# A change to a kernel

A Trainium2 kernel in Tile. Each change is traced through the code before it is run; then its result is given, and at the end why.

## The inputs

From the reference program:

~~~python
D_MODEL = 1024
BATCH = 1
SEQ = 1024
DEPTH = 1
DEC_BATCH = 1
DEC_SEQ = 32
PAST_LEN = 256
CHUNK = 64
HEAD_DIM = 64
H_MLSTM = 4
H_FOX = 8
G_GMLP = 4
D_MLSTM = H_MLSTM * HEAD_DIM
D_FOX = H_FOX * HEAD_DIM
D_GMLP = G_GMLP * HEAD_DIM
D_MIX = D_MLSTM + D_FOX + D_GMLP
MLP_CHUNK = 128
Q_BLOCK = 128
D_FF = ((8 * D_MODEL + 3 * 256 - 1) // (3 * 256)) * 256
IN_SIZES = (D_MLSTM, D_MLSTM, D_MLSTM, D_MLSTM, H_MLSTM, H_MLSTM, D_FOX, D_FOX, D_FOX, H_FOX, D_GMLP, D_GMLP)
N_IN = 4 * D_MLSTM + 2 * H_MLSTM + 3 * D_FOX + H_FOX + 2 * D_GMLP
ALPHA = (2 * DEPTH) ** 0.25
BETA = (8 * DEPTH) ** -0.25
LN_EPS = 1e-5
HN_EPS = 1e-6
FOX_SCALE = HEAD_DIM ** -0.5
kernel_name = "hybrid_mlstm_fox_gmlp_stream_step"
_drawn_inputs = setup_inputs
def setup_inputs(seed: int = 0) -> dict:
    key = jax.random.key(seed)
    ks = jax.random.split(key, 40)
    cnt = [0]
    def nk():
        cnt[0] += 1
        return ks[cnt[0] - 1]
    def nrm(shape, s=1.0):
        return s * jax.random.normal(nk(), shape, jnp.float32)
    def uni(shape, lo, hi):
        return jax.random.uniform(nk(), shape, jnp.float32, lo, hi)
    return {
        'x_prompt': nrm((BATCH, SEQ, D_MODEL)),
        'x_sample': nrm((DEC_BATCH, DEC_SEQ, D_MODEL)),
        'cache_fox_k': nrm((DEPTH, DEC_BATCH, PAST_LEN, H_FOX, HEAD_DIM)),
        'cache_fox_v': nrm((DEPTH, DEC_BATCH, PAST_LEN, H_FOX, HEAD_DIM)),
        'cache_fox_logf': jax.nn.log_sigmoid(3.5 + nrm((DEPTH, DEC_BATCH, PAST_LEN, H_FOX))),
        'state_mlstm_C': nrm((DEPTH, DEC_BATCH, H_MLSTM, HEAD_DIM, HEAD_DIM), 0.5),
        'state_mlstm_n': nrm((DEPTH, DEC_BATCH, H_MLSTM, HEAD_DIM), 0.5),
        'state_mlstm_m': nrm((DEPTH, DEC_BATCH, H_MLSTM)),
        'c_prompt': nrm((BATCH, D_MODEL)),
        'c_sample': nrm((DEC_BATCH, D_MODEL)),
        'w_ada': nrm((DEPTH, D_MODEL, 6 * D_MODEL), 0.5 * D_MODEL ** -0.5),
        'b_ada': nrm((DEPTH, 6 * D_MODEL), 0.05),
        'w_in': nrm((DEPTH, D_MODEL, N_IN), D_MODEL ** -0.5),
        'b_mlstm_i': nrm((DEPTH, H_MLSTM), 0.1),
        'b_mlstm_f': uni((DEPTH, H_MLSTM), 3.0, 6.0),
        'mlstm_norm_g': 1.0 + nrm((DEPTH, D_MLSTM), 0.05),
        'b_fox_f': uni((DEPTH, H_FOX), 2.0, 5.0),
        'gmlp_ln_g': 1.0 + nrm((DEPTH, D_GMLP), 0.05),
        'gmlp_ln_b': nrm((DEPTH, D_GMLP), 0.05),
        'gmlp_ws': nrm((DEPTH, G_GMLP, MLP_CHUNK, MLP_CHUNK), MLP_CHUNK ** -0.5),
        'gmlp_bs': 1.0 + nrm((DEPTH, G_GMLP, MLP_CHUNK), 0.1),
        'w_o': nrm((DEPTH, D_MIX, D_MODEL), BETA * D_MIX ** -0.5),
        'ln1_g': 1.0 + nrm((DEPTH, D_MODEL), 0.05),
        'ln1_b': nrm((DEPTH, D_MODEL), 0.05),
        'w_gate': nrm((DEPTH, D_MODEL, D_FF), D_MODEL ** -0.5),
        'w_up': nrm((DEPTH, D_MODEL, D_FF), D_MODEL ** -0.5),
        'w_down': nrm((DEPTH, D_FF, D_MODEL), BETA * D_FF ** -0.5),
        'ln2_g': 1.0 + nrm((DEPTH, D_MODEL), 0.05),
        'ln2_b': nrm((DEPTH, D_MODEL), 0.05),
    }
def setup_inputs(seed=0):
    import zlib
    import numpy as np
    out = dict(_drawn_inputs(seed))
    spreads = {}
    factors = {'cache_fox_logf': 31.829, 'mlstm_norm_g': 8.0, 'gmlp_bs': 3.118}
    for name, (base, spread) in spreads.items():
        noise = np.random.default_rng([zlib.crc32(name.encode()), seed]).standard_normal(out[name].shape)
        drawn = base * np.exp(spread * noise) if base else spread * noise
        out[name] = __import__('jax').numpy.asarray(drawn.astype(out[name].dtype))
    for name, factor in factors.items():
        out[name] = (out[name] * factor).astype(out[name].dtype)
    return out
~~~

## The kernel

This version passes the check below. Parts that the changes do not touch are left out, as marked.

~~~python
from contextlib import ExitStack
import concourse.bass as bass
import concourse.tile as tile
from concourse import mybir
from concourse.masks import make_causal_mask, make_identity, make_upper_triangular
F32 = mybir.dt.float32
F32R = mybir.dt.float32r
AF = mybir.ActivationFunctionType
ALU = mybir.AluOpType
AX = mybir.AxisListType
PSUM = bass.MemoryType.PSUM
DRAM = bass.MemoryType.DRAM
P = 128
D = 1024
KT = 8
S = 1024
T = 1056
NS = 32
PAST = 256
GO = (0, 512)
GN = (512, 544)
QD = 2
MM = (((0, 256), (256, 512)), ((0, 272), (272, 544)))
LN = MM
WIDE = ((0, 512),)
GROUPS = ((0, 3), (3, 3), (6, 4), (10, 4), (14, 4), (18, 4))
WOB = 5
UPF = 0
LWE = 1
NB = (3, 2, 2)
PRE = 5
EB = 4
T1 = (0, 0, 0, 2)
XB, AB = (3, 6)
HPA = 200
MLB = (1, 2, 3, 4, 5)
RESE = "pp"
ORDER = "q0 q1 f0 a g a f1 q2 S k1p g q3 f2 a f3 q4 a v s f4 q5 f5 a q6 o m0 m1 a m2 f6 m3 a q7 f7 G a"
FP = (0, 0)
RAW = 4
WAKE = (10, 11)
WB = 4
FF = 22
SJ = 3
TS = 1
ALPHA = 2.0 ** 0.25
LN_EPS = 1e-5
HN_EPS = 1e-6
NEG = -1e30
def weave(*parts):
    parts = list(parts)
    while parts:
        for p in list(parts):
            if next(p, parts) is parts:
                parts.remove(p)
def f(ap):
    return ap.bitcast(F32)
class Kernel:
    def __init__(self, ctx, tc, d):
        self.ctx, self.tc, self.nc, self.d = ctx, tc, tc.nc, d
        self.n = 0
        self.phase = "start"
    def pool(self, name, bufs=1, ctx=None, **kw):
        if "space" not in kw:
            kw["reuse_waits"] = "tile"
        return (ctx or self.ctx).enter_context(self.tc.tile_pool(name=name, bufs=bufs, **kw))
    def t(self, pool, shape, dt=F32, tag=None, bufs=None):
        self.n += 1
        kw = {} if bufs is None else {"bufs": bufs}
        return pool.tile(shape, dt, tag=tag, name=f"{self.phase}_{tag}_{self.n}", **kw)
    def load(self, out, in_):
        self.lastload = self.nc.sync.dma_start(out, in_)
        return self.lastload
    def store(self, out, in_, eng=None):
        return (eng or self.nc.sync).dma_start(out, in_)
    def traced(self, part):
        n = len(self.nc.cur_bb.bb.instructions)
        next(part)
        return self.nc.cur_bb.bb.instructions[n:]
    def tie(self, ins, target, engines):
        for i in ins:
            if i.engine in engines and "DMA" not in type(i).__name__ and "Dma" not in type(i).__name__:
                self.tc.add_manual_dep(i, target.ins.name, mybir.DependencyInfo(
                    mybir.DependencyClass.NoSync, mybir.DependencyReason.SCHED_ONLY), reason="order")
# ... lines 85 to 102 left out
    def gemm(self, ps, w, cols, xh, xl, start=True, stop=True):
        nc = self.nc
        n = len(w)
        for k in range(n):
            hi, lo = w[k][0][:, cols], w[k][1][:, cols]
            nc.tensor.matmul(ps, hi, xh(k), start=start and k == 0, stop=False)
            nc.tensor.matmul(ps, hi, xl(k), start=False, stop=False)
            self.lastmm = nc.tensor.matmul(ps, lo, xh(k), start=False, stop=stop and k == n - 1)
    def constants(self):
        nc, d = self.nc, self.d
# ... lines 113 to 153 left out
    def ada(self, units, pool, tag, bufs, ppool, ptag):
        self.phase = "ada"
        for _ in self.ada_parts(units, [self.ada_load(u, pool, tag, bufs) for u in units], ppool, ptag):
            pass
    def ada_load(self, u, pool, tag, bufs):
        raws = []
        for half in range(2):
            raws.append(self.t(pool, [P, 1024 if tag == "late" else 1056], F32, tag, bufs)[:, :1024])
            self.load(raws[half], self.d["w_ada"][u, :, half * 1024:(half + 1) * 1024])
        return raws
    def ada_parts(self, units, raws, ppool, ptag):
        self.phase = "ada"
        nc = self.nc
        n = len(units)
        ps = self.t(ppool, [P, 512], F32, ptag)
        steps = [(i, half) for half in ((0, 1) if units[0] < 8 else (1, 0)) for i in range(n)[::1 if half else -1]]
# ... lines 170 to 176 left out
        nc.scalar.copy(a, ps[:, :256])
        yield
        self.phase = "ada"
        pt = ps[:, 256:512]
# ... lines 181 to 186 left out
    def ada_end(self, u, po):
        for half in range(2):
            self.nc.vector.tensor_scalar(self.mod[:, u, half, :], po[:, half, :],
                                         self.colp[:, 2 * u + half:2 * u + half + 1],
                                         1.0 if half == 1 or u >= 16 else 0.0, ALU.add, ALU.add)
        if u >= 16:
            self.nc.vector.tensor_scalar(self.mod[:, u], self.mod[:, u], 1.0 / ALPHA, None, ALU.mult)
    def modcol(self, what, k):
        u, half = {"sh1": (k, 0), "sc1": (k, 1), "sh2": (8 + k, 0), "sc2": (8 + k, 1),
                   "g1": (16 + k // 2, k % 2), "g2": (20 + k // 2, k % 2)}[what]
        return [self.mod[:, u, half, j:j + 1] for j in range(2)]
    def parts(self, c, lo, hi):
        if c == 0 or hi <= 512:
            return ((lo, hi, 0),)
        return ((lo, 512, 0), (512, hi, 1)) if lo < 512 else ((lo, hi, 1),)
    def h1_mod(self, k, x, cuts=1):
        nc = self.nc
        sh, sc = self.modcol("sh1", k), self.modcol("sc1", k)
        h = self.t(self.p0, [P, T], F32, "h", 2)
        for i in range(cuts):
            s = slice(i * S // cuts, (i + 1) * S // cuts)
            nc.vector.tensor_scalar(h[:, s], x[:, s], sc[0], sh[0], ALU.mult, ALU.add)
        nc.vector.tensor_scalar(h[:, S:], x[:, S:], sc[1], sh[1], ALU.mult, ALU.add)
        return h
    def h1_split(self, k, h):
        nc = self.nc
        for g in range(2):
            hi, lo = self.h1t[g]
            src = h[:, GO[g]:GO[g] + GN[g]]
            nc.scalar.copy(hi[:, k, :], src)
            nc.vector.tensor_tensor(lo[:, k, :], src, f(hi[:, k, :]), ALU.subtract)
        nc.scalar.copy(self.hs[:, k], h[:, S:])
    def h1parts(self, o, n):
        g = o // 512
        o -= GO[g]
        return [lambda k, x=x: x[:, k, o:o + n] for x in self.h1t[g]]
    def ranges(self, groups):
        return [(GO[g] + a, b - a) for g in groups for a, b in MM[g]]
    def fm_unit(self, src, evac, groups=(0, 1), eng=None):
        self.phase = "fm"
        w = self.weights(src, KT, P, eng)
        for o, n in self.ranges(groups):
            ps = self.t(self.pg, [P, 512], F32, "g")
            self.gemm(ps[:, :n], w, slice(0, P), *self.h1parts(o, n))
            evac(o, n, ps[:, :n])
    def pinned(self, first, *engines):
        for e in engines:
            chain = [i for i in self.nc.cur_bb.bb.instructions[first:] if i.engine == e]
            for a, b in zip(chain, chain[1:]):
                self.tc.add_manual_dep(b, a.name, mybir.DependencyInfo(
                    mybir.DependencyClass.NoSync, mybir.DependencyReason.SCHED_ONLY), reason="pinned")
    def fm_first(self, src):
        nc = self.nc
        N = 384
        eng = mybir.EngineType
        first = len(nc.cur_bb.bb.instructions)
        parts = [(m, o) for o in (0, 512) for m in range(3)]
        banks = [self.t(p, [P, 512], F32, x) for p, x in
                 ((self.pg, "g"), (self.pg, "g"), (self.pg, "g"), (self.pss, "s"), (self.pss, "s"), (self.po, "o"))]
        araw, xs, raw, ada, halves, w = {}, {}, {}, {}, [], {}
        def wake(n):
            for _ in range(n):
                nc.tensor.matmul(banks[5][:, :P], self.onesm, self.onesm, start=True, stop=True)
        def loads(k, a):
            if k < KT:
                xs[k] = self.t(self.p0, [P, T], F32, "x", XB)
                self.lastx = self.load(xs[k], self.d["xT"][k])
                if k % 2 == 0:
                    raw[k] = self.t(self.wp, [P, 1024], F32, "raw", RAW)[:, :2 * N]
                    self.load(raw[k], src[:, k * N:(k + 2) * N])
            if a < KT:
                araw[a] = self.ada_load(a, self.p0, "araw", AB)
        def unit(k):
            ada[k] = self.ada_parts((k,), (araw[k],), self.pt, "t")
            next(ada[k])
        def split(k):
            hi, lo = (self.t(self.wp, [P, 1024], F32R, x, WB)[:, :2 * N] for x in ("whi", "wlo"))
            nc.scalar.copy(hi, raw[k])
            return hi, lo, lambda: nc.vector.tensor_tensor(lo, raw[k], f(hi), ALU.subtract)
        def product(k, i, n):
            (m, o), ps = parts[i], banks[i]
            hi, lo = (y[:, k % 2 * N + m * P:k % 2 * N + m * P + P] for y in w[k - k % 2])
            xh, xl = (x(k) for x in self.h1parts(o, 512))
            if n != 1:
                nc.tensor.matmul(ps, hi, xh, start=k == 0, stop=False)
            if n != 0:
                nc.tensor.matmul(ps, hi, xl, start=False, stop=False)
                nc.tensor.matmul(ps, lo, xh, start=False, stop=k == KT - 1)
        def sample(k):
            ps = self.t(self.pt, [P, 512], F32, "t")
            for q in range(4):
                c = k - 3 + q
                nc.tensor.matmul(ps[32 * q:32 * q + 32, :N], self.hs[:, c, :],
                                 raw[c - c % 2][:, c % 2 * N:c % 2 * N + N], start=True, stop=True)
            return ps
# ... lines 282 to 286 left out
        unit(0)
        next(ada[0], None)
        wake(WAKE[1])
        *w[0], lower = split(0)
# ... lines 291 to 340 left out
        self.phase = "tm"
# ... lines 342 to 357 left out
    def sample_tile(self, w, ncol, evac):
        nc = self.nc
        ps = self.t(self.pg, [P, 512], F32, "g")
        n = ncol // 4
        for k in range(KT - 1, -1, -1):
            for q in range(4):
                nc.tensor.matmul(ps[32 * q:32 * q + 32, :n], self.hs[:, k, :], w[k][:, n * q:n * q + n],
                                 start=k == KT - 1, stop=k == 0)
        r = self.t(self.sm, [P, 512], F32, "gms", 1)[:NS][:, :ncol]
        for q in range(4):
            nc.scalar.copy(r[:, n * q:n * q + n], ps[32 * q:32 * q + 32, :n])
        evac(8, r, NS, *([ps] if ncol == 512 else []))
# ... lines 370 to 390 left out
    def evac_raw(self, dst):
        nc = self.nc
        def evac(tt, ps, n, bank=None):
            if tt < 8:
                raw = self.t(self.sm, [P, 256], F32, "traw", 2)
                nc.scalar.copy(raw, ps[:, :256])
                self.store(dst[:, tt, :], raw)
            else:
                self.store(dst[:n, tt, :], ps[:n, :256])
        return evac
    def rstd(self, out, var, eps, sp, tag, bufs=1):
        nc = self.nc
        nc.scalar.activation(out, var, AF.Ln, bias=eps)
        nc.scalar.activation(out, out, AF.Exp, scale=-0.5)
        v = self.t(sp, list(out.shape), F32, tag, bufs)
        nc.vector.scalar_tensor_tensor(v, var, eps, out, ALU.add, ALU.mult)
        nc.vector.scalar_tensor_tensor(v, v, -0.5, out, ALU.mult, ALU.mult)
        nc.vector.scalar_tensor_tensor(out, v, 1.5, out, ALU.add, ALU.mult)
    def evac_qk(self, h, act=False):
        nc = self.nc
        def evac(o, n, ps):
# ... lines 412 to 429 left out
    def decay(self, out, h, rows, tiles):
        j0, j1 = tiles
        self.load(f(out).rearrange("p (j q) -> p j q", q=P),
                  self.dfs.rearrange("(j h) r q -> h r j q", h=8)[h, rows, j0:j1])
    def head_tiles(self, h, nq, nk):
        b = self.foxbufs
        t = lambda shape, tag, bufs: self.t(self.mx, shape, F32R, tag, bufs)
        return (t([P, nk], "k1", b[0]), t([68, nk], "k2", b[2]), t([P, nq], "qp", b[1]), t([68, nq], "q2", b[1]),
                t([P, nk // P, P], "v", b[3]))
# ... lines 439 to 441 left out
        self.phase = "head"
# ... lines 443 to 467 left out
    def evac_mqk(self, i, scale):
        nc = self.nc
        def evac(o, n, ps):
            r = self.t(self.sq, [P, 272], F32, "qkr", 2)
            nc.scalar.activation(r[:, :n], ps, AF.Copy, scale=scale)
            self.store(self.dmqk[:, i, o:o + n], r[:, :n])
        return evac
    def gates(self):
        self.phase = "gates"
# ... lines 477 to 480 left out
        def small(p, *dims):
            n = 1
            for x in dims:
                n *= x
            y = few[:p, at[0]:at[0] + n]
            at[0] += n
            return y.rearrange("p (a b) -> p a b", a=dims[0]) if len(dims) > 1 else y
        R = 36
# ... lines 489 to 562 left out
        self.phase = "gates"
# ... lines 564 to 568 left out
        A = scan[1][:, 64:]
        E = small(R, 2)
# ... lines 571 to 574 left out
        EI = small(R, 2, 9)
# ... lines 576 to 607 left out
    def mlstm_states(self):
        nc, d = self.nc, self.d
        self.C = self.t(self.cst, [P, 2, 130], F32, "C")
        self.Cs = self.t(self.cst, [P, 2, 130], F32, "Cs")
        nc.gpsimd.memset(self.C, 0.0)
        self.load(self.Cs, d["state_C"])
        self.d0c = self.t(self.cst, [P, 2, 9], F32, "d0c")
        for i in range(2):
            src = self.dd0.rearrange("(a two) j -> two a j", two=2)[i]
            self.load(self.d0c[64 * i:64 * i + 64], src.partition_broadcast(64))
    def mlstm(self, j):
        self.phase = "mlstm"
        nc, mx = self.nc, self.mx
        L = P if j < 8 else NS
        C = self.C if j < 8 else self.Cs
# ... lines 623 to 644 left out
        self.phase = "mlstm"
# ... lines 646 to 650 left out
        st = self.t(self.pss, [P, 512], F32, "s")
# ... lines 652 to 656 left out
        self.phase = "mlstm"
# ... lines 658 to 664 left out
        self.phase = "mlstm"
# ... lines 666 to 679 left out
        self.phase = "mlstm"
# ... lines 681 to 695 left out
        self.phase = "mlstm"
# ... lines 697 to 717 left out
        self.phase = "mlstm"
        self.to_mix(hm.rearrange("p h e -> p (h e)"), j, L, 0, mx)
    def to_mix(self, x, j, L, k0, pool, bank=None):
        nc = self.nc
        ps = bank or self.t(self.pt, [P, 512], F32, "t")
        for i in range(2):
            nc.tensor.transpose(ps[:, i * P:i * P + L], x[:L, i * P:(i + 1) * P], self.ident[:L, :L])
        s = self.t(pool, [P, 2, P], F32, "mtot", 1)
        nc.scalar.copy(s[:, :, :L], ps[:, :256].rearrange("p (i q) -> p i q", i=2)[:, :, :L])
        c = min(j // 4, 1)
        o = j * P - GO[c]
        self.store(self.dmix[c][:, k0:k0 + 2, o:o + L], s[:, :, :L])
# ... lines 730 to 737 left out
        x, (st, mv, r) = self.gx, self.gst
# ... lines 739 to 773 left out
        self.phase = "fox"
# ... lines 775 to 871 left out
    def sample_decay(self):
        self.phase = "foxd"
# ... lines 874 to 883 left out
        F, M = (t([72, N], x, 1)[64:72] for x in ("mw", "mb"))
# ... lines 885 to 890 left out
    def fox_sample(self):
        self.phase = "foxs"
        nc, d = self.nc, self.d
        t = lambda shape, tag, bufs=1, dt=F32: self.t(self.mx, shape, dt, tag, bufs)
        N = PAST + NS
# ... lines 896 to 905 left out
        for g in range(2):
# ... lines 907 to 943 left out
            for a in range(2):
                self.store(self.dmix[1][64 * a:64 * a + 64, 2 + 2 * g:4 + 2 * g, 512:544], res[:, :, a], nc.scalar)
    def ln_begin(self, eng, pivot=True, sum=True):
        t = lambda tag: self.t(self.pn, [P, 544], F32, tag, 2)
        return {"zs": t("zs"), "qs": t("qs"), "pv": t("pv"), "eng": eng, "pivot": pivot, "sum": sum,
                "order": range(KT), "late": (), "rest": [], "off": {}, "bank": (self.pt, "t"), "last": None}
    def ln_pivot(self, st, z, sl):
        nc = self.nc
        n = sl.stop - sl.start
        pool, tag = st["bank"]
        ps = self.t(pool, [P, 512], F32, tag)
        nc.tensor.matmul(ps[:, :n], self.onesm, z[:, sl], start=True, stop=True)
        if st["sum"]:
            st["off"][sl.start] = ps[:, :n]
            self.ln_off(st, z, sl)
            return
        nc.scalar.activation(st["pv"][:, sl], ps[:, :n], AF.Copy, scale=float(D // P))
        nc.vector.tensor_tensor(z[:, sl], z[:, sl], st["pv"][:, sl], ALU.subtract)
    def ln_off(self, st, z, sl):
        self.nc.vector.scalar_tensor_tensor(z[:, sl], st["off"][sl.start], -float(D // P), z[:, sl], ALU.mult, ALU.add)
    def ln_sum(self, st, z, m, sl):
        nc = self.nc
        o = st["order"]
        if m == o[0]:
            nc.scalar.activation(st["qs"][:, sl], z[:, m, sl], AF.Square)
            return
        if st["last"] and m != o[7]:
            sq = self.t((self.pg, self.pu)[m % 2], [P, 512], F32, self.utag[m % 2])[:, :sl.stop - sl.start]
        else:
            sq = self.t(self.p2, [P, 272], F32, "tmp", 4)[:, :sl.stop - sl.start]
        nc.scalar.activation(sq, z[:, m, sl], AF.Square)
        add = lambda: nc.vector.tensor_tensor(st["qs"][:, sl], st["qs"][:, sl], sq, ALU.add)
        if st["last"]:
            with self.tc.issue_after(self.lastz.ins):
                st["last"].pop()()
            st["last"].append(add if m != o[7] else None)
            add = lambda: None
        if m in st["late"]:
            st["rest"].append((z[:, m, sl], sq))
            return
        st["eng"].tensor_tensor(st["zs"][:, sl], z[:, o[0], sl] if m == o[1] else st["zs"][:, sl],
                              z[:, m, sl], ALU.add)
        add()
    def ln_means(self, st, sl):
        out = []
        for i, x in enumerate(("zs", "qs")):
            p = self.t(self.pt, [P, 512], F32, "t")[:, :sl.stop - sl.start]
            parts = [st[x][:, sl]] + [y[i] for y in st["rest"]]
            for n, y in enumerate(parts):
                self.nc.tensor.matmul(p, self.onesm, y, start=n == 0, stop=n == len(parts) - 1)
            out.append(p)
        st["rest"] = []
        return out
    def ln_rstd(self, r, v, out=None):
        nc = self.nc
        out = r if out is None else out
        nc.scalar.activation(r, v, AF.Ln)
        nc.scalar.activation(r, r, AF.Exp, scale=-0.5)
        nc.vector.scalar_tensor_tensor(v, v, -0.5, r, ALU.mult, ALU.mult)
        nc.vector.tensor_tensor(v, v, r, ALU.mult)
        return nc.vector.scalar_tensor_tensor(out, v, 1.5, r, ALU.add, ALU.mult)
    def ln_stats(self, st, sl):
        nc = self.nc
        pm, pq = self.ln_means(st, sl)
        v = self.t(self.p2, [P, 272], F32, "tmp", 4)[:, :sl.stop - sl.start]
        nc.scalar.activation(v, pm, AF.Square)
        nc.vector.scalar_tensor_tensor(v, pq, self.epsa, v, ALU.add, ALU.subtract)
        r, e = st["pv"][:, sl], st["qs"][:, sl]
        self.ln_rstd(r, v)
        nc.vector.scalar_tensor_tensor(e, pm, -1.0, r, ALU.mult, ALU.mult)
        return r, e
    def wide_tiles(self):
        return [self.t(self.ph, [P, KT * 544], F32R, x, 1)[:, :KT * 512].rearrange("p (k n) -> p k n", k=KT)
                for x in ("ah", "al")]
    KORDER = ((2, 3, 4, 6, 7, 5, 0, 1), (6, 7, 0, 1, 2, 3, 4, 5))
    def operand(self, c, pool):
        if c == 0:
            if 0 not in self.hh:
                self.hh[0], self.hl[0] = ({0: x, 256: x[:, :, 256:]} for x in self.wide_tiles())
            return
        new = lambda tag, n: self.t(pool, [P, KT * 272], F32R, tag, 1)[:, :KT * n].rearrange("p (k n) -> p k n", k=KT)
        self.hh[c], self.hl[c] = ({a: new(f"{x}{a}", b - a) for a, b in MM[c]} for x in ("ah", "al"))
    def wo_mix(self, c, ks):
        self.phase = f"wo{c}"
        nc = self.nc
        if c == 0:
# ... lines 1030 to 1034 left out
            return
        for a, b in MM[c]:
            for k in ks:
                r = self.t(self.p2, [P, 272], F32, "tmp", 4)[:, :b - a]
# ... lines 1039 to 1042 left out
    def wo_res(self, a, b, k):
        self.load(self.z[0][:, k:k + 2, a:b], self.d["xT"][k:k + 2, :, a:b].rearrange("k p n -> p k n"))
    def wo(self, c, st, cuts, eng, res=None):
        self.phase = f"wo{c}"
# ... lines 1047 to 1067 left out
    def wo_range(self, st, a, b, order, kept, pool):
# ... lines 1069 to 1071 left out
        for m in order:
            self.phase = "wo0"
            if a == 0 and m % 2 == 0:
                self.wo_res(a, b, m)
            w = kept.get(m) or self.weights(self.d["w_o"][m], KT, P, None, pool if 3 <= m < 6 else None)
            if a == 0 and m in (5, 7):
                with self.tc.issue_after(self.lastload.ins):
                    for k in ((2, 6), (4, 0))[m // 7]:
                        self.wo_res(*MM[0][1], k)
            kept[m] = w
            ps = self.t(self.pg, [P, 512], F32, "g")
            self.gemm(ps[:, :b - a], [w[k] for k in ko], slice(0, P), lambda i: hh[:, ko[i], :b - a],
                      lambda i: hl[:, ko[i], :b - a])
            self.sublayer_end(0, self.z[0], m, ps, "g1", st, a, b)
            yield
    def sublayer_end(self, c, z, m, ps, gate, st, a, b):
        sl = slice(a, b)
        pivot = st and st["pivot"]
        less = lambda: self.nc.gpsimd.tensor_tensor(z[:, m, sl], z[:, m, sl], st["pv"][:, sl], ALU.subtract)
        first = st and m == st["order"][0]
        if pivot and not first and st["sum"]:
            self.ln_off(st, z[:, m], sl)
        g = self.modcol(gate, m)
        for x, y, i in self.parts(c, a, b):
            self.lastz = self.nc.vector.scalar_tensor_tensor(z[:, m, x:y], ps[:, x - a:y - a], g[i], z[:, m, x:y],
                                                             ALU.mult, ALU.add)
        if pivot and not first and not st["sum"]:
            less()
        if pivot and first:
            self.ln_pivot(st, z[:, m], sl)
        if st and st["sum"]:
            self.ln_sum(st, z, m, sl)
    def ln1(self, c, st, a, b):
        self.phase = f"lna{c}"
        nc, z, hh, hl, sl = self.nc, self.z[c], self.hh[c][a], self.hl[c][a], slice(a, b)
        r, e = self.ln_stats(st, sl)
        if c == 0:
            yield from self.ln1_pairs(z, hh, hl, sl, r, e)
            return
        for k in range(KT):
            yield
            self.phase = f"lna{c}"
            zk = z[:, k, sl]
            nc.vector.tensor_tensor(zk, zk, r, ALU.mult)
            (nc.gpsimd if c and k % 4 == 1 else nc.vector).tensor_tensor(zk, zk, e, ALU.add)
            h = self.t(self.p2, [P, 272], F32, "tmp", 4)[:, :b - a]
            for x, y, i in self.parts(c, a, b):
# ... lines 1119 to 1124 left out
    def ln1_pairs(self, z, hh, hl, sl, r, e):
# ... lines 1126 to 1128 left out
        for k in range(0, KT, 2):
            yield
            self.phase = "lna0"
            zk = z[:, k:k + 2, sl]
            with self.tc.issue_after(last.ins) if last else ExitStack():
                nc.vector.tensor_tensor(zk, zk, two(r), ALU.mult)
            last = nc.vector.tensor_tensor(zk, zk, two(e), ALU.add)
# ... lines 1136 to 1141 left out
    def ln1_res(self, c):
        self.phase = f"lna{c}"
        for a, b in MM[c]:
            for k in range(KT):
                zk = self.z[c][:, k, a:b]
                if RESE[c] == "p":
                    self.nc.gpsimd.tensor_scalar(zk, zk, self.colp[:, 48 + k:49 + k], self.colp[:, 56 + k:57 + k],
                                                 ALU.mult, ALU.add)
                else:
                    self.nc.scalar.activation(zk, zk, AF.Identity, bias=self.colp[:, 56 + k:57 + k],
                                              scale=self.colp[:, 48 + k:49 + k])
    def ln_consts(self):
        nc = self.nc
        self.lng = self.t(self.cst, [P, KT, 2], F32, "lng")
        self.lnb = self.t(self.cst, [P, KT, 2], F32, "lnb")
        for i in range(2):
            nc.vector.tensor_tensor(self.lng[:, :, i], self.colp[:, 48:56], self.mod[:, 8:16, 1, i], ALU.mult)
            nc.vector.tensor_tensor(self.lnb[:, :, i], self.colp[:, 56:64], self.mod[:, 8:16, 1, i], ALU.mult)
            nc.vector.tensor_tensor(self.lnb[:, :, i], self.lnb[:, :, i], self.mod[:, 8:16, 0, i], ALU.add)
    def up_weights(self, j):
        return [self.weights(self.d["w_gu"][j][:, i * 1024:(i + 1) * 1024], KT, P) for i in range(2)]
    def up(self, c, j, act, pool, cuts, w=None):
        self.phase = f"up{c}"
        nc, hh, hl = self.nc, self.hh[c], self.hl[c]
        ah, al = act[j] = [self.t(pool, [P, GN[c]], F32R, x, 5) for x in ("acth", "actl")]
        w = w or self.up_weights(j)
        for a, b in cuts:
            ps = []
            for i in range(2):
                p = self.t((self.pg, self.pu)[i], [P, 512], F32, self.utag[i])[:, :b - a]
                self.gemm(p, w[i], slice(0, P), lambda k: hh[a][:, k, :b - a], lambda k: hl[a][:, k, :b - a])
                if c == 0 and (j, i) in ((0, 1), (1, 0)) and b == 512:
                    eng = mybir.EngineType
                    self.tie(self.tied[j], self.lastmm, (eng.PE, eng.Activation, eng.DVE))
                ps.append(p)
                if i == 0:
                    yield
                    self.phase = f"up{c}"
            if a == cuts[0][0]:
                sil = self.t(self.p2, [P, 544], F32, "sil", 2)
            s = sil[:, a:b]
            nc.scalar.activation(s, ps[0], AF.Exp, scale=-1.0)
            nc.scalar.activation(s, s, AF.Ln, bias=self.one)
            nc.scalar.activation(s, s, AF.Exp, scale=-1.0)
            nc.vector.tensor_tensor(s, ps[0], s, ALU.mult)
            nc.vector.tensor_tensor(s, ps[1], s, ALU.mult)
            nc.scalar.copy(ah[:, a:b], s)
            self.lastact = nc.vector.tensor_tensor(al[:, a:b], s, f(ah[:, a:b]), ALU.subtract)
            yield
            self.phase = f"up{c}"
    def sums(self):
        i = self.nsum
        self.nsum += 1
        blocks = lambda j: self.d["w_gu"][j].rearrange("p (b n) -> p b n", b=4)
        if i < FF:
            with self.tc.issue_after(self.lastload.ins):
                self.store(self.dp[i], blocks(i)[:, 2:3].to_broadcast([P, 2, 512]))
        if SJ <= i - 1 < FF:
            self.nc.gpsimd.dma_start(self.dp[i - 1], blocks(i - 1)[:, 0:4:3], accum_op=ALU.add)
    def sup_operand(self, ks):
# ... lines 1202 to 1207 left out
        def load(k):
            self.phase = "sup"
            x, y = ((self.t(self.px, [P, 544], F32, z, 1) for z in ("c", "uv")) if k % 2 else
                    (f(self.t(self.px, [P, 544], F32R, z, 1)) for z in ("w2h", "w2l")))
            self.load(x, self.dh[:, k])
            self.load(y, self.dh[:, k + 4])
            return x, y
        loaded = {k: load(k) for k in ks[:2]}
        yield
        for k in ks:
            self.phase = "sup"
# ... lines 1219 to 1226 left out
            if k + 2 in ks:
                loaded[k + 2] = load(k + 2)
            yield
    def sup(self, j, act, pool):
        self.phase = "sup"
        nc = self.nc
        tt = nc.vector.tensor_tensor
        hh, hl, T = self.hh[1], self.hl[1], self.T
        ah, al = act[j] = [self.t(pool, [P, GN[1]], F32R, x, 5) for x in ("acth", "actl")]
        raw = [self.t(self.wp, [P, 1024], F32, "raw", RAW)[:, :1024] for _ in range(2)]
        raw.append(self.t(self.px, [P, 544], F32, "w2", 1)[:, :512])
        self.load(raw[0], self.d["w_gu"][j][:, :1024])
        self.load(raw[1], self.dp[j].rearrange("p b n -> p (b n)"))
        self.load(raw[2], self.d["w_gu"][j][:, 1536:])
        lo, hi = slice(0, 512), slice(512, 1024)
        def split(h, l, x):
            nc.scalar.copy(h, x)
            tt(l, x, f(h), ALU.subtract)
            return [(h[:, k * P:k * P + P], l[:, k * P:k * P + P]) for k in range(x.shape[1] // P)]
        big = lambda x: split(*(self.t(self.wp, [P, 1024], F32R, y, WB)[:, :1024] for y in ("whi", "wlo")), x)
        w1 = big(raw[0])
        tt(raw[0][:, lo], raw[0][:, lo], raw[1][:, hi], ALU.add)
        tt(raw[0][:, hi], raw[0][:, hi], raw[0][:, lo], ALU.add)
        w3 = big(raw[0])
        w4 = big(raw[1])
        w2 = split(*(self.t(self.px, [P, 544], F32R, x, 1)[:, :512] for x in ("w2h", "w2l")), raw[2])
        own = lambda t, k0: (lambda k: hh[t][:, k0 + k], lambda k: hl[t][:, k0 + k])
        com = lambda i: tuple(lambda k, t=t: t[:, k, 272 * (i % 2):272 * (i % 2) + 272] for t in T[i // 2])
        n = [0]
        def prod(w, x):
            n[0] += 1
            ps = self.t((self.pg, self.pu)[n[0] % 2], [P, 512], F32, self.utag[n[0] % 2])[:, :272]
            self.gemm(ps, w, slice(0, P), *x)
            return ps
        a, b = slice(0, 272), slice(272, 544)
        u1 = self.t(self.p2, [P, 272], F32, "tmp", 4)
        x = self.t(self.p2, [P, 544], F32, "sil", 2)
        uv = self.t(self.px, [P, 544], F32, "uv", 1)
        c = self.t(self.px, [P, 544], F32, "c", 1)
        nc.scalar.copy(u1, prod(w1[:4], own(0, 0)))
        tt(x[:, a], prod(w1[4:], own(0, 4)), u1, ALU.add)
        tt(uv[:, a], u1, prod(w3[:4], com(0)), ALU.subtract)
        tt(uv[:, b], prod(w4[4:], com(1)), uv[:, a], ALU.add)
        tt(x[:, b], prod(w3[4:], own(272, 4)), uv[:, b], ALU.add)
        s = self.t(self.p2, [P, 544], F32, "sil", 2)
        nc.scalar.activation(s, x, AF.Exp, scale=-1.0)
        nc.scalar.activation(s, s, AF.Ln, bias=self.one)
        nc.scalar.activation(s, s, AF.Exp, scale=-1.0)
        tt(s, x, s, ALU.mult)
        two = lambda y: y.rearrange("p (t n) -> p t n", t=2)
        tt(two(c), prod(w4[:4], com(3)).unsqueeze(1).to_broadcast([P, 2, 272]), two(uv), ALU.add)
        tt(c[:, a], prod(w2, com(2)), c[:, a], ALU.add)
        nc.vector.scalar_tensor_tensor(c, c, -1.0, s, ALU.mult, ALU.mult)
        nc.scalar.copy(ah, c)
        self.lastact = tt(al, c, f(ah), ALU.subtract)
    def last_weights(self, dst, units):
        nc = self.nc
        j0, nj = GROUPS[-1]
        w = nj * 256
        out = {}
        for i, (hi, lo) in zip(units, dst):
            raw = self.t(self.wp, [P, 1024], F32, "raw", RAW)
            self.load(raw[:, :w], self.d["w_dn"][i][:, j0 * 256:(j0 + nj) * 256])
            nc.scalar.copy(hi, raw[:, :w])
            (nc.gpsimd if LWE else nc.vector).tensor_tensor(lo, raw[:, :w], f(hi), ALU.subtract)
            out[i] = [(hi[:, k * 256:(k + 1) * 256], lo[:, k * 256:(k + 1) * 256]) for k in range(nj)]
        return out
    def down(self, c, g, act, cuts, st=None, kept=None, turns=iter(())):
        j0, nj = GROUPS[g]
        for m in st["order"] if st else range(KT):
            self.phase = f"dn{c}"
            if kept:
                w = kept[m // 2]
            elif m % 2 == 0:
                w = self.weights(self.d["w_dn"][m // 2][:, j0 * 256:(j0 + nj) * 256], nj, 256)
            for a, b in cuts:
                p = self.t((self.pg, self.pu)[m % 2], [P, 512], F32, self.utag[m % 2])
                self.gemm(p[:, :b - a], w, slice(m % 2 * P, m % 2 * P + P), lambda k: act[j0 + k][0][:, a:b],
                          lambda k: act[j0 + k][1][:, a:b])
                self.sublayer_end(c, self.z[c], m, p, "g2", st, a, b)
            next(turns, None)
    def ln2(self, c, st, a, b, aff, late=False):
        self.phase = f"lnb{c}"
        nc, z, sl = self.nc, self.z[c], slice(a, b)
        eng = {"p": nc.gpsimd, "v": nc.vector}
        pm, pq = self.ln_means(st, sl)
        mean = st["zs"][:, sl]
        v = self.t(self.p2, [P, 272], F32, "tmp", 4)[:, :b - a]
        nc.scalar.activation(v, pm, AF.Square)
        nc.scalar.copy(mean, pm)
        first = nc.vector.scalar_tensor_tensor(v, pq, self.epsa, v, ALU.add, ALU.subtract)
        r = st["pv"][:, sl]
        less = lambda k: nc.vector.tensor_tensor(z[:, k, sl], z[:, k, sl], mean, ALU.subtract)
        scale = self.ln_rstd(r, v)
        if late:
            with self.tc.issue_after(first.ins):
                for k in range(3):
                    less(k)
        yield
        for k in range(KT):
            self.phase = f"lnb{c}"
            zk = z[:, k, sl]
            g, o = self.colp[:, 64 + k:65 + k], self.colp[:, 72 + k:73 + k]
            if not late:
                less(k)
            elif k >= 3:
                with self.tc.issue_after(scaled.ins):
                    less(k)
            scaled = nc.vector.tensor_tensor(zk, zk, r, ALU.mult)
            if aff[k] == "a":
                nc.scalar.activation(zk, zk, AF.Identity, bias=o, scale=g)
            else:
                eng[aff[k]].tensor_scalar(zk, zk, g, o, ALU.mult, ALU.add)
            k0 = k - k % 2
            if k % 2:
                nc.sync.dma_start(
                    self.d["o_yT"][k0:k + 1, :, GO[c] + a:GO[c] + b].rearrange("k p n -> p k n"), z[:, k0:k + 1, sl])
            yield
    def ln2_half(self, st, a, b):
        self.phase = "lnb1"
# ... lines 1347 to 1356 left out
        scaled = self.ln_rstd(r0, v, r)
        with self.tc.issue_after(first.ins):
            for k in range(3):
                less(k)
        yield
        for k in range(KT):
            self.phase = "lnb1"
            if k >= 3:
                with self.tc.issue_after(scaled.ins):
                    less(k)
            scaled = nc.vector.tensor_tensor(z[:, k, sl], z[:, k, sl], r, ALU.mult)
            self.ln2_end(k, a, b, nc.sync)
            yield
    def ln2_end(self, k, a, b, eng, vector=False):
        nc, z = self.nc, self.z[1]
        zk = z[:, k, a:b]
        g, o = self.colp[:, 64 + k:65 + k], self.colp[:, 72 + k:73 + k]
        if vector:
            nc.vector.tensor_scalar(zk, zk, g, o, ALU.mult, ALU.add)
        else:
            nc.scalar.activation(zk, zk, AF.Identity, bias=o, scale=g)
        k0 = k if k >= 6 else k - 1
        if k % 2 or k == 6:
            eng.dma_start(self.d["o_yT"][k0:k + 1, :, GO[1] + a:GO[1] + b].rearrange("k p n -> p k n"), z[:, k0:k + 1, a:b])
    def ln2_last(self, st, a, b):
        self.phase = "lnb1"
# ... lines 1383 to 1385 left out
        for p, parts in ((pm, [st["zs"][:, sl]] + [x for x, _ in st["rest"]]), (pq, [st["qs"][:, sl], st["rest"][-1][1]])):
            for i, y in enumerate(parts):
                nc.tensor.matmul(p, self.onesm, y, start=i == 0, stop=i == len(parts) - 1)
        v, r = bank(self.pg, "g"), bank(self.pg, "g")
        s = self.t(self.p2, [P, 272], F32, "tmp", 4)[:, :n]
# ... lines 1391 to 1398 left out
        nc.scalar.activation(r0, r0, AF.Exp, scale=-0.5)
        with self.tc.issue_after(first.ins):
            last = less(2)
        for k in range(3, KT):
            nc.gpsimd.tensor_tensor(z[:, k, sl], z[:, k, sl], mean, ALU.subtract)
        with self.tc.issue_after(last.ins):
            nc.vector.scalar_tensor_tensor(v, v, -0.5, r0, ALU.mult, ALU.mult)
            nc.vector.tensor_tensor(v, v, r0, ALU.mult)
            nc.vector.scalar_tensor_tensor(r, v, 1.5, r0, ALU.add, ALU.mult)
            for k in range(KT):
                zk = z[:, k, sl]
                nc.vector.tensor_tensor(zk, zk, r, ALU.mult)
                self.ln2_end(k, a, b, nc.scalar if k == 6 else nc.sync, k in (5, 7))
    def mixers(self):
        def slow(part):
            for _ in part:
                yield
                yield
        for h in range(8):
            if h == 1:
                self.fox_sample()
            parts = [self.fox(h, ((4, 5), (6, 7)))]
            if h == 0:
                self.tied = [self.traced(parts[0])]
            if h in MLB:
                part = self.mlstm(self.nextm)
                if h == 1:
                    self.tied += [self.traced(part) + self.traced(part)]
                parts.append(slow(part))
                self.nextm += 1
            weave(*parts)
    def run(self):
        nc, tc, d = self.nc, self.tc, self.d
        dr = self.pool("dr", space=DRAM)
        t = lambda shape, tag: self.t(dr, shape, F32, tag)
        self.dqh = t([8, P, T], "dqh")
        self.dql = t([8, P, T], "dql")
        self.dv = t([P, 8, 1024], "dv")
        self.dmqk = t([P, 4, T], "dmqk")
        self.dmv = t([P, 9, 256], "dmv")
        self.dmo = t([P, 9, 256], "dmo")
        self.dfs = t([64, 6, P], "dfs")
        self.dsf = t([8, 2, PAST + NS], "dsf")
        self.dM = t([36, P], "dM")
        self.dd0 = t([4, 9], "dd0")
        self.dh = t([P, KT, GN[1]], "dh")
        self.dp = {j: t([P, 2, 512], f"dp{j}") for j in range(SJ, FF)}
        self.T = []
        self.nsum = SJ
        self.dmix = [t([P, KT, GN[c]], f"dmix{c}") for c in range(2)]
        self.pg = self.pool("pg", NB[0], space=PSUM)
# ... lines 1450 to 1475 left out
        after = ExitStack()
        after.enter_context(tc.issue_after(self.lastx.ins))
        self.load(self.rowp, d["rowp"])
        self.load(self.wsp, d["wsT"])
# ... lines 1480 to 1485 left out
        def more(n):
            for u in rest[:n]:
                self.ada((u,), self.pl, "late", 2, self.pt, "t")
            del rest[:n]
# ... lines 1490 to 1492 left out
        def group(units):
            def go():
                first = len(nc.cur_bb.bb.instructions)
                target = self.lastmm
                for _ in self.ada_parts(units, raws, self.pt, "t"):
                    pass
                self.tie(nc.cur_bb.bb.instructions[first:], target, (mybir.EngineType.PE,))
                self.phase = "tm"
            raws = [self.ada_load(u, pe, "early", EB) for u in units]
            return go
        with tc.issue_after(self.lasth):
            self.tm_unit(w1[0], 264, self.evac_v(0))
        self.tm_unit(w1[1], 264, self.evac_v(1), between={0: group((16, 17))})
# ... lines 1506 to 1509 left out
        gates = self.gates()
        next(gates)
        more(T1[3])
        self.foxbufs = (2, 2, 2, 2, 3)
        self.heads = {}
        def emit(x):
            eng = nc.gpsimd if x[-1] == "p" else nc.vector
            x = x.rstrip("p")
            i = int(x[1:] or 0)
            if x[0] == "g":
                next(gates, None)
                return ()
            if x[0] == "f":
                return self.fox(i, ((0, 1, 2, 3),))
            if x[0] == "m":
                return self.mlstm(i)
            if x[0] == "q":
                self.head_unit(i)
            elif x[0] == "k":
                self.fm_unit(w3[0], self.evac_mqk(3, 0.125), eng=eng)
            elif x[0] == "S":
                self.sample_decay()
            elif x[0] == "G":
                self.tm_unit(d["w_in_g"], 512, self.evac_gmlp, range(9), eng=eng)
            elif x[0] == "s":
                self.mlstm_states()
            elif x[0] == "a":
                more(1)
            else:
                self.tm_unit(w2["vo".index(x)], 256, self.evac_raw((self.dmv, self.dmo)["vo".index(x)]), eng=eng)
            return ()
        for x in ORDER.split():
            if x[0] in "fm" and HPA:
                with tc.high_priority(HPA):
                    weave(*[iter(emit(y)) for y in x.split("+")])
            else:
                weave(*[iter(emit(y)) for y in x.split("+")])
        after.close()
        self.nextm = 4
        s2.close()
        sl.close()
        self.pz = self.pool("pz")
        self.p2 = self.pada = self.pool("p2")
        self.hh, self.hl, self.z = {}, {}, {}
        self.operand(0, self.ph)
        with tc.issue_after(self.lastq.ins):
            self.wo_mix(0, self.KORDER[0][:6])
        for h in range(QD, PRE):
            self.fm_unit(w3[1 + h], self.evac_qk(h), (1,))
        self.wo_mix(0, self.KORDER[0][6:])
        self.z[0] = self.t(self.pz, [P, KT, GN[0]], F32, "z0", 1)
        self.pn = self.pool("pn")
        self.ln_consts()
        st = self.ln_begin(nc.vector)
        st["bank"] = (self.pss, "s")
        with ExitStack() as s7:
            pw = self.pool("pw", ctx=s7)
            kept = {}
            weave(self.wo_range(st, *MM[0][0], range(KT), kept, pw))
            del kept[0], kept[1]
            weave(self.wo_range(st, *MM[0][1], (2, 6, 7, 3, 4, 5, 0, 1), kept, pw), self.ln1(0, st, *MM[0][0]))
        weave(self.ln1(0, st, *MM[0][1]))
        with ExitStack() as s7:
            pq = self.pool("pq", ctx=s7)
            for u, h in enumerate(range(PRE, 8)):
                self.fm_unit(w3[1 + h], self.evac_qk(h, True), (1,))
                if u:
                    self.ada((18 + 2 * u, 19 + 2 * u), pq, "late", 6, self.pt, "t")
        self.ln1_res(0)
        s1.close()
        s4 = ExitStack()
        self.mx = self.pool("mx1", ctx=s4, side="right")
        self.foxbufs = (2, 1, 1, 1, 2)
        self.mixers()
        s5 = ExitStack()
        pa = self.pool("pa0", ctx=s5)
        self.pu, self.utag = self.pg, "gg"
        act = {}
        last = len(GROUPS) - 1
        for g, (j0, nj) in enumerate(GROUPS):
            if g == WOB:
                s4.close()
                s3.close()
                self.pu, self.utag = self.pool("pu", 3, space=PSUM), "gu"
                pb = self.pb = self.pool("pb", side="right")
                weave(self.up(0, j0 + 1, act, pa, MM[0]))
                self.operand(1, pb)
                with tc.issue_after(self.lastz.ins):
                    self.wo_mix(1, self.KORDER[1])
                stb = self.ln_begin(nc.gpsimd)
                self.wo(1, stb, MM[1], nc.vector, pb)
                self.operand(1, pb)
                def norm():
                    for a, b in MM[1]:
                        yield from self.ln1(1, stb, a, b)
                self.sums()
                def fill():
                    for j in range(j0 + 2, j0 + nj):
                        self.sums()
                        yield from self.up(0, j, act, pa, MM[0])
                weave(fill(), norm())
                continue
            for j in range(j0 + (g > 0), j0 + nj + (g < last)):
                weave(self.up(0, j, act, pa, WIDE if 0 < j < GROUPS[-1][0] else MM[0]))
            if g == WOB - 1:
                st = self.ln_begin(nc.gpsimd, sum=False)
                self.down(0, g, act, WIDE, st)
            else:
                self.down(0, g, act, WIDE)
        st.update(pivot=False, sum=True)
        self.down(0, last, act, MM[0], st)
        self.ln1_res(1)
        self.st0 = st
        s5.close()
        pa = self.pool("pa1")
        act = {}
        self.px = self.pool("px")
        operand = self.sup_operand(range(4))
        next(operand)
        def norm0():
            for a, b in LN[0]:
                yield from self.ln2(0, self.st0, a, b, "aaaaaaaa")
        norm0 = norm0()
        turns = [1, 1, 2, 2, 2, 1] * 2
        for g, (j0, nj) in enumerate(GROUPS):
            for j in range(j0 + (g > 0), min(j0 + nj + (g < last), FF - TS)):
                if self.nsum <= FF:
                    self.sums()
                if j >= SJ:
                    self.sup(j, act, pa)
                    with tc.issue_after(self.lastact.ins):
                        for _ in range(turns.pop(0) if turns else 0):
                            next(norm0, None)
                    continue
                for i, _ in enumerate(self.up(1, j, act, pa, MM[1])):
                    if 0 < 2 * j + i // 2 < 5 and i % 2:
                        with tc.issue_after(self.lastact.ins):
                            next(operand, None)
            if g < last:
                st = self.ln_begin(nc.gpsimd, sum=False) if g == last - 1 else None
                self.down(1, g, act, MM[1], st)
        st.update(pivot=False, sum=True, order=(4, 5, 6, 7, 0, 1, 2, 3))
        n = nj * 256
        t = self.t(self.pz, [P, 4, n], F32R, "z0", 1)
        w = self.last_weights(((t[:, 0], t[:, 1]), (t[:, 2], t[:, 3])), (2, 3))
        act2 = dict(act)
        for half, (a, b) in enumerate(LN[1][::-1]):
            if half == 0:
                wt = {j: self.up_weights(j) for j in range(FF - TS, FF)}
            for j in range(FF - TS, FF):
                weave(self.up(1, j, (act, act2)[half], pa, ((a, b),), wt[j]))
            if half:
                st["late"], st["last"] = st["order"][6:], [lambda: None]
            else:
                h, l = (self.t(pb, [P, KT * 272], F32R, f"{x}{a}", 1) for x in ("ah", "al"))
                w.update(self.last_weights(((h[:, :n], l[:, :n]), (h[:, n:2 * n], l[:, n:2 * n])), (0, 1)))
            self.down(1, last, (act, act2)[half], ((a, b),), st, w, end if half else iter(()))
            if half:
                self.ln2_last(st, a, b)
            else:
                end = self.ln2_half(st, a, b)
                next(end)
def build(tc, d):
    with ExitStack() as ctx:
        Kernel(ctx, tc, d).run()
_OUTS = {
# ... lines 1676 to 1679 left out
def _layout(inputs):
# ... lines 1681 to 1683 left out
    def units(w, ncol):
        K, N = w.shape
        return w.reshape(K // 128, 128, N // ncol, ncol).transpose(2, 1, 0, 3).reshape(N // ncol, 128, -1)
# ... lines 1687 to 1729 left out
def _collect(r):
# ... lines 1731 to 1734 left out
    def state(C, m):
        C = np.stack([C[64 * i:64 * i + 64, :, 65 * i:65 * i + 65] for i in range(2)])
        C = C.transpose(2, 0, 1, 3).reshape(1, 1, 4, 64, 65)
        return C[..., :64], C[..., 64], m.reshape(1, 1, 4)
# ... lines 1739 to 1744 left out
def program(arrays):
    import concourse.bacc as bacc
    nc = bacc.Bacc("TRN2", target_bir_lowering=False, num_devices=1, dynamic_dma_scratch_size=4096)
    d = {k: nc.dram_tensor(k, v.shape, mybir.dt.from_np(v.dtype), kind="ExternalInput").ap()
         for k, v in arrays.items()}
    for k, s in _OUTS.items():
        d[k] = nc.dram_tensor(k, s, F32, kind="ExternalOutput").ap()
    with tile.TileContext(nc, schedule_with_timeline_sim=True) as tc:
        build(tc, d)
    return nc
def kernel(**inputs):
    from concourse.bass_utils import run_bass_kernel_spmd
    arrays = _layout(inputs)
    nc = program(arrays)
    r = run_bass_kernel_spmd(nc, [arrays], core_ids=[0])
    return _collect(r.results[0])
~~~

## The check

Each version is built for the chip and then run in the instruction-level simulator with its race detector on. The run must end, and the outputs must be finite and agree with the reference within bounds. A version can fail by a data race, a semaphore race, a deadlock, NaN or inf, wrong values, a read of memory that it has not written, or a refusal by the build. The simulator fills memory that was never written with NaN and refuses most reads of bytes that still belong to an earlier tile. Tile gives a tile its slot at its first write; tiles of one tag take their slots in the order in which the code first writes them, while other ready work may be reordered; a deadlock over slots is found when the kernel is built. The race detector takes semaphore waits and drains, with what follows from them, as order. Queue order serves between TensorE's matmuls and transposes, except in the row-tile case below; on another engine it does not order a compute instruction's write after an earlier compute instruction's read, whatever the distance. It also counts as data races, when nothing orders them, two engines on one PSUM bank and 32-partition quadrant, reads included; two matmuls from different row tiles of one tiling mode into one bank and quadrant; and two Pool instructions in which different Q7 cores both read or both write the same 16 partitions, the cores being counted from each operand's start partition. A wait on an engine's compute instruction covers its earlier compute instructions. Most reads of SBUF or PSUM bytes last written under another tensor's name are refused, padding included.

## Change 1, to the kernel above

~~~diff
--- before.py
+++ after.py
@@ -33,7 +33,8 @@
 T1 = (0, 0, 0, 2)
 XB, AB = (3, 6)
 HPA = 200
-MLB = (1, 2, 3, 4, 5)
+MLB = ()
+FB = (2, 2, 2, 2, 2)
 RESE = "pp"
 ORDER = "q0 q1 f0 a g a f1 q2 S k1p g q3 f2 a f3 q4 a v s f4 q5 f5 a q6 o m0 m1 a m2 f6 m3 a q7 f7 G a"
 FP = (0, 0)
@@ -1170,7 +1171,7 @@
             for i in range(2):
                 p = self.t((self.pg, self.pu)[i], [P, 512], F32, self.utag[i])[:, :b - a]
                 self.gemm(p, w[i], slice(0, P), lambda k: hh[a][:, k, :b - a], lambda k: hl[a][:, k, :b - a])
-                if c == 0 and (j, i) in ((0, 1), (1, 0)) and b == 512:
+                if c == 0 and (j, i) in ((0, 1), (1, 0)) and b == 512 and j < len(self.tied):
                     eng = mybir.EngineType
                     self.tie(self.tied[j], self.lastmm, (eng.PE, eng.Activation, eng.DVE))
                 ps.append(p)
@@ -1422,7 +1423,7 @@
                 self.tied = [self.traced(parts[0])]
             if h in MLB:
                 part = self.mlstm(self.nextm)
-                if h == 1:
+                if h == MLB[0]:
                     self.tied += [self.traced(part) + self.traced(part)]
                 parts.append(slow(part))
                 self.nextm += 1
@@ -1545,7 +1546,7 @@
             else:
                 weave(*[iter(emit(y)) for y in x.split("+")])
         after.close()
-        self.nextm = 4
+        self.nextm = 9 - len(MLB)
         s2.close()
         sl.close()
         self.pz = self.pool("pz")
@@ -1579,7 +1580,7 @@
         s1.close()
         s4 = ExitStack()
         self.mx = self.pool("mx1", ctx=s4, side="right")
-        self.foxbufs = (2, 1, 1, 1, 2)
+        self.foxbufs = FB
         self.mixers()
         s5 = ExitStack()
         pa = self.pool("pa0", ctx=s5)
~~~

### Trace

1. The diff, in order.
 - `MLB = ()` replaces `(1, 2, 3, 4, 5)`, and `FB = (2, 2, 2, 2, 2)` is new. MLB decides at which heads `mixers` adds an `mlstm` part.
 - `up` gains `j < len(self.tied)` before `self.tie(...)`; it touches manual scheduling edges only.
 - `mixers` compares `h == MLB[0]` in place of `h == 1`.
 - `self.nextm = 9 - len(MLB)` replaces 4.
 - `self.foxbufs = FB` replaces `(2, 1, 1, 1, 2)`; it touches pool `mx1`, tags `qp`, `k2`, `q2`, `v`.

2. Does `MLB[0]` raise an IndexError on the empty tuple? It stands inside `if h in MLB:`. For h = 0, 1 and 7 alike, `h in ()` is false, so the index is never evaluated. The build does not stop there.

3. Does `self.tied[j]` run out of range? At h = 0, `self.tied = [self.traced(parts[0])]` gives one entry. The `+=` for the second entry lies in the skipped branch, so the length is 1. In `up(0, ...)`, (j, i) = (0, 1) passes `0 < 1` and ties the fox instructions. (1, 0) fails `1 < 1`, so no tie is made. The missing edges are `NoSync` scheduling edges, so no semaphore wait goes with them.

4. What do the new buffer counts do? `head_tiles` indexes b[0] for `k1`, b[1] for `qp` and `q2`, b[2] for `k2`, and b[3] for `v`. The old values are 2, 1, 1, 1; the new ones are 2, 2, 2, 2. One extra slot appears for each of `qp`, `q2`, `k2` and `v`. If nq and nk were as large as 544 and 1056, that is 2176 + 2176 + 4224 bytes, and for `v` 1056 × 4 = 4224 bytes if nk/128 were about eight, near 12.5 KiB per partition. Against that, all the `mlstm` tiles in `mx1` go, of which `mtot` (2 × 128 × 4 = 1024 bytes) is printed. The other `mlstm` tiles and the full pool sum are left out, so the total cannot be formed. A space refusal is possible but not shown.

5. Which `mlstm` chunks still run? The bytes `mlstm` handles are j = 0..8, since `L = P if j < 8 else NS`. `ORDER` holds `m0 m1 m2 m3`, emitted through `return self.mlstm(i)`. Before the change, `nextm` began at 4 and heads 1 to 5 took j = 4, 5, 6, 7, 8. Now `nextm` is 9 and the branch never runs. `ORDER` is unchanged and contains no `m4` to `m8`. The printed `mixers` is the only other caller. Chunks 4 to 8 therefore run nowhere.

6. What did those chunks write? `mlstm` ends with `self.to_mix(hm.rearrange("p h e -> p (h e)"), j, L, 0, mx)`, and `to_mix` stores `self.dmix[c][:, k0:k0 + 2, o:o + L]` with `c = min(j // 4, 1)` and `o = j * P - GO[c]`.
 - j = 0: c = 0, o = 0; j = 3: c = 0, o = 384. `dmix0` rows k = 0, 1 are complete.
 - j = 4: c = 1, o = 0; j = 6: o = 256; j = 8: o = 512, L = 32. These are absent now.

 So `dmix1[:, 0:2, 0:544]` loses its writers.

7. Does another writer fill k = 0, 1 of `dmix1`? `fox_sample` stores `2 + 2 * g:4 + 2 * g`, which is k = 2..5 for g = 0, 1, at columns 512:544. The remaining mix rows belong to the other mixers: D_MIX is 256 + 512 + 256, so two k rows are mLSTM, four are fox and two are gMLP. The fox prompt and gMLP stores are in left-out lines, but their data are other rows. `dmix1` is a fresh DRAM tile of pool `dr`, with no printed clear.

8. Is the region read? With `g == WOB`, `self.wo_mix(1, self.KORDER[1])` runs, and `KORDER[1]` is `(6, 7, 0, 1, 2, 3, 4, 5)`. Its loop takes `for k in ks` in both ranges (0, 272) and (272, 544) and allocates `r` of the range's width. The load is in left-out lines, yet k = 0 and 1 are visited and every mix row has to enter the output product. So the load of k = 0 reads DRAM that was never written, NaN in the simulator, on every schedule.

9. Further loss: the state `C` stops after chunk 3 and `Cs` after its load, so the final mLSTM state outputs lose their updates too. Where these are stored is partly left out.

10. Weighing: the index and tie guards hold and space remains unformed. The certain fault is the unwritten `dmix1` rows 0 and 1, read by `wo_mix(1)`; the read comes before any NaN it spreads through `gemm` into the residual stream. The forecast is a read of never-written memory, with NaN on the way as the near alternative.

Verdict before the run: it reads memory that it has not written, or goes out of bounds (chance of passing: 2 in 100).

### Result

The version produced NaN or inf.

~~~text
NonfiniteError: start_dmix1_32_88 has 34816 nan elements, 100%
~~~

## Why change 1 failed

Another version passed the same check. Against the failing version (the hunks that bear on the fault; 7 others are left out):

~~~diff
--- before.py
+++ after.py
@@ -33,8 +33,7 @@
 T1 = (0, 0, 0, 2)
 XB, AB = (3, 6)
 HPA = 200
-MLB = ()
-FB = (2, 2, 2, 2, 2)
+MLB = (1, 2, 3, 4, 5)
 RESE = "pp"
 ORDER = "q0 q1 f0 a g a f1 q2 S k1p g q3 f2 a f3 q4 a v s f4 q5 f5 a q6 o m0 m1 a m2 f6 m3 a q7 f7 G a"
 FP = (0, 0)
@@ -1546,7 +1545,7 @@
             else:
                 weave(*[iter(emit(y)) for y in x.split("+")])
         after.close()
-        self.nextm = 9 - len(MLB)
+        self.nextm = 4
         s2.close()
         sl.close()
         self.pz = self.pool("pz")
~~~

`MLB = ()` makes `if h in MLB:` false at every head, so the `part = self.mlstm(self.nextm)` in `mixers` never runs. `ORDER` emits only `m0` to `m3`. Chunks 4 to 8 are therefore never built, and their `to_mix` stores `self.dmix[c][:, k0:k0 + 2, o:o + L]` with c = 1 and `k0` 0 never write `dmix1` rows 0 and 1.

`wo_mix(1, self.KORDER[1])` visits rows 6, 7, then 0, in pieces of `MM[1]`. A piece is 128 × 272 = 34816 elements, the message's count, and all of it is the simulator's NaN fill. Likely it is row 0, columns 0 to 272; the message names only the tensor, and the load line is left out. The deciding rule, that unwritten memory holds NaN, is the check's; the missing writer comes from the code.

`MLB = (1, 2, 3, 4, 5)` with `self.nextm = 4` brings back chunks 4 to 8 at heads 1 to 5. That is a cure, since real data is stored again; the old formula, 9 − 5, also gives 4, so the tuple does the work.

A chip would be harmed (not run): the code leaves the mLSTM part of positions 512 onward and of the sample out, and stale DRAM bytes enter the output product.

The trace in hindsight. Steps 5 to 8 decided it: no caller for chunks 4 to 8, no other printed writer of rows 0 and 1, and a reader in `wo_mix`. The result shows the read was met, in a block of 128 × 272. Step 10 and the verdict put the wrong kind first: the run was recorded as NaN or inf, which step 10 named only as the near alternative.

Step 4 is false in a number: "for `v` 1056 × 4 = 4224 bytes if nk/128 were about eight". The shape `[P, nk // P, P]` gives 8 × 128 × 4 = 4096, so its sum is 12672 bytes. The finding does not rest on it. The space doubt is settled: the build went through.

Step 8 relied on the left-out load line, and step 9 on left-out `mlstm` lines. The state loss of step 9 was not reached; the passing version runs all nine chunks and lacks it.

To carry over. When a change empties or shortens a list that schedules work, count the indices still covered by all callers and follow the stores of each dropped one to its reader.
